# A change to a kernel

A Trainium2 kernel in raw Bass. Each change is traced through the code before it is run; then its result is given, and at the end why.

## The inputs

From the reference program:

~~~python
D_MODEL = 1024
BATCH = 1
SEQ = 256
DEPTH = 2
CTX_LEN = 256
GRID_W = 64
ATTN_WIDTH = D_MODEL // 2
RWKV_WIDTH = D_MODEL - ATTN_WIDTH
ATTN_QK_DIM = 64
ATTN_V_DIM = 2 * ATTN_QK_DIM
ATTN_HEADS = ATTN_WIDTH // ATTN_V_DIM
ROPE_THETA = 10000.0
Q_BLOCK = 128
SUBLN_EPS = 1e-5
RWKV_HEAD = 64
RWKV_HEADS = RWKV_WIDTH // RWKV_HEAD
DECAY_LORA = 32
AAA_LORA = 32
MV_LORA = 32
GATE_LORA = 96
LNX_EPS = 64e-5
IN_SIZES = (ATTN_WIDTH, ATTN_WIDTH, ATTN_WIDTH,
            RWKV_WIDTH, RWKV_WIDTH, RWKV_WIDTH,
            2 * DECAY_LORA, 2 * AAA_LORA, GATE_LORA)
N_IN = sum(IN_SIZES)
D_FF = 2816
N_EXPERTS = 8
TOP_K = 2
D_FF_EXPERT = 3584
NORM_EPS = 1e-6
kernel_name = "hybrid_diffattn_rwkv7_moe_dit"
~~~

The reference program's inputs, by name, type and shape:

~~~text
x: float32 [1, 256, 1024]
c: float32 [1, 1024]
ctx: float32 [1, 256, 1024]
c_ctx: float32 [1024]
ada_w: float32 [2, 1024, 6144]
ada_b: float32 [2, 6144]
norm1_g: float32 [2, 1024]
norm2_g: float32 [2, 1024]
w_in: float32 [2, 1024, 3296]
w_out: float32 [2, 1024, 1024]
diff_lambda: float32 [2, 4, 64]
subln_g: float32 [2, 128]
rwkv_mu: float32 [2, 3, 2, 512]
rwkv_w0: float32 [2, 2, 512]
rwkv_w2: float32 [2, 2, 32, 512]
rwkv_a0: float32 [2, 2, 512]
rwkv_a2: float32 [2, 2, 32, 512]
rwkv_v0: float32 [1, 512]
rwkv_v1: float32 [1, 512, 32]
rwkv_v2: float32 [1, 32, 512]
rwkv_g2: float32 [2, 96, 512]
rwkv_k_k: float32 [2, 512]
rwkv_k_a: float32 [2, 512]
rwkv_r_k: float32 [2, 512]
lnx_w: float32 [2, 512]
lnx_b: float32 [2, 512]
ffn_w1: float32 [1, 1024, 2816]
ffn_w3: float32 [1, 1024, 2816]
ffn_w2: float32 [1, 2816, 1024]
router_w: float32 [1, 1024, 8]
exp_w1: float32 [1, 8, 1024, 3584]
exp_w3: float32 [1, 8, 1024, 3584]
exp_w2: float32 [1, 8, 3584, 1024]
final_g: float32 [1024]
~~~

## The kernel

This version passes the check below. Parts that the changes do not touch are left out, as marked.

~~~python
from contextlib import ExitStack
import itertools
import math
import numpy as np
import concourse.bass as bass
from concourse import mybir
F32 = mybir.dt.float32
F32R = mybir.dt.float32r
I32 = mybir.dt.int32
ALU = mybir.AluOpType
ACT = mybir.ActivationFunctionType
AX = mybir.AxisListType
P = 128
# ... lines 14 to 16 left out
NTOK = CTX + LAT
DEPTH = 2
HALF = 512
CC = HALF // P
QK = 64
# ... lines 22 to 28 left out
CH = 64
NCH = NTOK // CH
LEVELS = 6
STEPS = NCH
N_MT = 8
DECAY = math.exp(-0.5)
NORM_EPS, SUBLN_EPS, LNX_EPS = 1e-6, 1e-5, 64e-5
SLOTS = 128
MAX_ITEMS = N_EXP + (2 * LAT) // (SLOTS + 1)
C_IDENT, C_ONES, C_ONESBD, C_PERM, C_UPPER, C_IOTA = (k * P for k in range(6))
# ... lines 39 to 64 left out
    inv = (10000.0 ** (-np.arange(0, 32, 2, dtype=np.float32) / 32)).astype(np.float32)
# ... lines 66 to 77 left out
    cols, at, tiles = {}, 0, []
    for rows in VEC_TILES:
        first = at
# ... lines 81 to 89 left out
A_COL = A_GAIN + DEPTH * 32
A_H = 4000
A_X = A_H + 4096
A_Z = A_X
A_V = A_Z + 16384
# ... lines 95 to 120 left out
(K_LAM, K_NLAM, K_SUBG, K_MU1, K_KA1, K_EPS, K_WC, K_CS, K_SMALL) = (
    0, 2, 4, 6, 30, 38, 42, 106, 122)
SEQ_END = 138
# ... lines 124 to 127 left out
class Banks:
    def __init__(self, psum, full, free):
        self.psum, self.full, self.free = psum, full, free
        self.uses, self.where, self.turn = [0] * 8, {}, 0
        self.kept = set()
    def take(self, pe, key, bank=None):
        b = self.turn % 8 if bank is None else bank
        while bank is None and b in self.kept:
            b = (b + 1) % 8
        self.turn = b + 1
        if self.uses[b]:
            pe.wait_ge(self.free[b], self.uses[b])
        self.uses[b] += 1
        self.where[key] = (b, self.uses[b])
        return self.psum[b]
    def fill(self, ins, key):
        ins.then_inc(self.full[self.where[key][0]], 1)
    def see(self, eng, key):
        b, n = self.where[key]
        eng.wait_ge(self.full[b], n)
        return self.psum[b]
    def release(self, eng, key):
        eng.sem_inc(self.free[self.where[key][0]], 1)
    def done(self, ins, key):
        ins.then_inc(self.free[self.where[key][0]], 1)
    def released(self, eng, key):
        b, n = self.where[key]
        eng.wait_ge(self.free[b], n)
    def all_free(self, pe):
        for b in range(8):
            if self.uses[b]:
                pe.wait_ge(self.free[b], self.uses[b])
# ... lines 160 to 167 left out
class LoopCount:
# ... lines 169 to 177 left out
    def end(self, n):
        return self.base + n * self.per
def hybrid_backbone(nc, inp, out, vf_dram, x_dram):
    ctx = ExitStack()
    with ctx:
# ... lines 183 to 186 left out
        with nc.sbuf_tensor("tail", [P, ARENA - A_TAIL], F32) as tail:
            pass
        wparts = ctx.enter_context(nc.sbuf_tensor("weight_parts", [P, 2 * PARTS, SLOT2], F32R))
        tparts = ctx.enter_context(nc.sbuf_tensor("token_parts", [P, 2, (DC + D_FFE // P) * SLOTS], F32R))
# ... lines 191 to 194 left out
        psum_all = ctx.enter_context(nc.psum_tensor("ps", [P, 8, 512], F32))
        psum = [psum_all[:, b, :] for b in range(8)]
        named = {}
        def ev(name):
            if name not in named:
                named[name] = ctx.enter_context(nc.semaphore(name))
            return named[name]
        def at(off, *dims):
            n = int(np.prod(dims))
            assert off + n <= A_TAIL or off >= A_TAIL
            v = front[:, off:off + n] if off < A_TAIL else tail[:, off - A_TAIL:off - A_TAIL + n]
            if len(dims) == 2:
                v = v.rearrange("p (a b) -> p a b", a=dims[0])
            if len(dims) == 3:
                v = v.rearrange("p (a b c) -> p a b c", a=dims[0], b=dims[1])
            return v
        banks = Banks(psum, [ev(f"bank_full{b}") for b in range(8)], [ev(f"bank_free{b}") for b in range(8)])
        ring_full = [ev(f"ring_full{k}") for k in range(RING)]
        cols, vec_tiles, n_vec = vector_columns()
        ident, ones, onesbd = at(C_IDENT, P), at(C_ONES, P), at(C_ONESBD, P)
# ... lines 215 to 221 left out
        col = at(A_COL, SEQ_END)
# ... lines 223 to 225 left out
        epsc = {NORM_EPS: col[:, K_EPS:K_EPS + 1], SUBLN_EPS: col[:, K_EPS + 1:K_EPS + 2],
                LNX_EPS: col[:, K_EPS + 2:K_EPS + 3]}
        hT = at(A_H, DC, NTOK)
# ... lines 229 to 231 left out
        def first(l):
            return 0 if l < DEPTH - 1 else CTX
# ... lines 234 to 251 left out
        vT = at(A_V, CC, NTOK)
        bon = at(A_BON, CC, NTOK)
        Za = [at(A_Z + (0 + d) * 2048, CC, NTOK) for d in range(2)]
        Ra = [at(A_Z + (2 + d) * 2048, CC, NTOK) for d in range(2)]
# ... lines 256 to 262 left out
        kinv = at(A_COL + K_SMALL, 16)
        ksq = Ra[1]
        at_chunk = iter(range(A_S, A_S + 34 * NTOK, NTOK))
        both = lambda: at(next(at_chunk), 2, CC, CH)
        def stacked(w):
            first_ = next(at_chunk)
            for _ in range(2 * w // CH - 1):
                next(at_chunk)
            return at(first_, 2, 2 * CC * w)
        GH = [stacked(2 * CH) for _ in range(3)]
        GHT = [[t[:, d].rearrange("p (h c a b) -> p h c a b", h=2, c=CC, a=2) for d in range(2)] for t in GH]
        KBs, VUs = stacked(CH), stacked(CH)
# ... lines 275 to 281 stand in the diff
            return psum_all[:, b:b + 2, 0:w]
        zr = at(A_Z, 4, CC * NTOK)
# ... lines 284 to 304 left out
        flat = tparts.rearrange("p a b -> p (a b)")
# ... lines 306 to 338 left out
        def ring_words(n):
            return A_RING + n % RING * SLOT
# ... lines 341 to 352 left out
        def ada_arrived(eng, u, k):
            _, sem, times = ada_place(u, k)
# ... lines 355 to 364 left out
        def ffn_words(t):
            n = load_at[ffn_key(t)]
            return at(ring_words(n), loads[n][2] * 256)
        held_back = {load_at["wout", l, 2]: l for l in range(DEPTH)}
        asq = [at(ring_words(n), CC, NTOK) for n in sorted(held_back)]
        def ring_view(n):
            _, _, nk, nn = loads[n]
            return at(ring_words(n), nk, nn)
        def ring_wait(pe, key):
            n = load_at[key]
            ring_landed(pe, n)
            return ring_view(n)
        def chunk_of(d, n):
            if d == 0:
                return n
            return 3 - n if n < 4 else 11 - n
        def with_y(l, n):
            return l < DEPTH - 1 or n >= 4
# ... lines 383 to 441 left out
        def _(pe):
            mm = nc.tensor.matmul
            pe.sem_inc(ev("item_pe"), PRIME)
            def product(key, outs, bank=None):
                bank = banks.take(pe, key, bank)
                for view, terms in outs:
                    for n, (a, b) in enumerate(terms):
                        ins = mm(view(bank), a, b, start=(n == 0), stop=(n == len(terms) - 1))
                banks.fill(ins, key)
                return ins
# ... lines 452 to 490 left out
            def norm(tag, n0, sqv, w):
                n_t = w // P
# ... lines 493 to 523 left out
            def project(l):
# ... lines 525 to 546 left out
                def key_spread(hh):
                    pe.wait_ge(ev("kn_inv"), 2 * l + hh + 1)
                    for q in range(2):
                        bank = banks.take(pe, ("ks", l, 2 * hh + q))
                        for t in range(4):
                            for h in range(2):
                                at_ = 8 * q + 2 * t + h
                                ins = mm(bank[CH * h:CH * h + CH, t * P:(t + 1) * P],
                                         kinv[:, at_:at_ + 1].broadcast_to([P, CH]), ident, start=(t == 0), stop=True,
                                         skip_group_check=True)
# ... lines 557 to 630 left out
            def attention(l):
# ... lines 632 to 650 left out
                def outputs(n):
                    s, h, qt = units[n]
                    if qt == 1:
                        banks.released(pe, ("wt", l, n - 1))
                        banks.released(pe, ("wt", l, n))
                        product(("o", l, s, h), [(lambda b: b[:, 0:256],
                                                  [(vtok[:, kt, h * P:(h + 1) * P], WT[(n // 2) % 2][:, kt, :])
                                                   for kt in range(2 if s == 0 else 4)])])
# ... lines 659 to 663 left out
                for n in range(len(units) + 3):
# ... lines 665 to 673 left out
                    if n >= 3:
                        outputs(n - 3)
                    if 2 <= n < len(units) + 2:
                        turned(n - 2)
                    if l == 0 and n >= 3:
# ... lines 679 to 693 stand in the diff
                pe.wait_ge(ev("rates_used"), 8 * (l + 1))
                pe.wait_ge(ev("values_final"), CC * (l + 1))
                def small(key, a, b, to, place, begin=True, end=True):
                    if begin:
                        banks.take(pe, key, to)
                    for cc in range(CC):
                        for d in range(2):
                            for h in range(2):
                                bank, r_out = place(d, h)
                                ins = mm(psum[to + bank][r_out, cc * CH:(cc + 1) * CH], a(d, cc, h), b(d, cc, h),
                                         start=begin and cc == 0, stop=end, skip_group_check=True)
                    if end:
                        banks.fill(ins, key)
                    return ins
                straight = lambda d, h: (d, halves[h])
                crossed = lambda d, h: (d, halves[(h + d) % 2])
                to_stack = lambda d, h: (h, halves[1 - d])
                def after_straight(n, y):
                    k = sum(1 + with_y(l_, n_) for l_ in range(l + 1) for n_ in range(1, STEPS) if (l_, n_) < (l, n))
                    pe.wait_ge(ev("straight"), k + 1 + y)
                def of(tile):
                    return lambda d, cc, h: tile[halves[h], d, cc, :]
                def tokens(arrays, n):
                    def get(d, cc, h):
                        t0 = chunk_of(d, n) * CH
                        return arrays[d][halves[h], cc, t0:t0 + CH]
                    return get
                def gram(n, d):
                    key = "GH", l, n, d
                    banks.take(pe, key, P_OUT)
                    for cc in range(CC):
                        c0 = cc * NTOK + chunk_of(d, n) * CH
                        for h in range(2):
                            r = halves[h]
                            to = psum[P_OUT + h][:, cc * P:(cc + 1) * P].rearrange("p (a b) -> p a b", a=2)
                            kb = KBa[d][r, cc, chunk_of(d, n)].rearrange("p k t -> p (k t)")
                            if with_y(l, n):
                                ins = mm(to, kb, zr[r, d::2, c0:c0 + CH], start=(cc == 0), stop=True,
                                         skip_group_check=True)
                            else:
# ... lines 734 to 747 stand in the diff
                        for cc in range(CC):
                            ins = nc.tensor.transpose(psum[P_OUT + d][:, cc * P:(cc + 1) * P],
                                                      KBa[d][:, cc, chunk_of(d, n)].rearrange("p k t -> p (k t)"),
                                                      ident)
                    banks.fill(ins, ("KB", l, n))
                def level(b, n):
                    pe.wait_ge(ev("mt_ready"), mt_no(l, n, b) + 1)
                    pe.wait_ge(ev("x_ready"), (LEVELS - 1) * (STEPS * l + n) + b)
                    small(("T", l, n, b), of(MT[mt_no(l, n, b) % N_MT]), of(X), P_T, crossed)
                def doubled(b, n):
                    banks.released(pe, ("T", l, n, b))
                    if b > 1:
                        banks.released(pe, ("XT", l, n, b - 1))
# ... lines 761 to 824 stand in the diff
                t0 = first(l)
                wo = {}
                def attention_part(j):
                    w = ring_wait(pe, ("wout", l, j))
                    for q in range(2):
                        c = 2 * j + q
                        wo[c] = banks.take(pe, ("wo", l, c), 4 + c)
# ... lines 832 to 834 left out
                n_t = (NTOK - t0) // P
# ... lines 836 to 844 left out
                def spread(cc, bank):
                    pe.wait_ge(ev("y_inv"), l + 1)
                    bank = banks.take(pe, ("ys", l, cc), bank)
                    for t in range(n_t):
                        for h in range(2):
                            at_ = 8 * cc + 2 * t + h
                            ins = mm(bank[CH * h:CH * h + CH, t0 + t * P:t0 + (t + 1) * P],
                                     yinv[:, at_:at_ + 1].broadcast_to([P, CH]), ident, start=(t == 0), stop=True,
                                     skip_group_check=True)
# ... lines 854 to 870 left out
                for c in range(4):
                    w = ring_wait(pe, ("wout", l, c // 2))
# ... lines 873 to 881 left out
            def w_out(l):
                t0 = first(l)
                for j in range(2, 4):
                    w = ring_wait(pe, ("wout", l, j))
                    for q in range(2):
                        product(("wo", l, 2 * j + q), [
                            (lambda b: b[:, t0:NTOK],
                             [(w[:, k, q * P:(q + 1) * P], hT[:, k, t0:NTOK]) for k in range(DC)])])
                        ada_tile(3 + 2 * l, 2 * (j - 2) + q, 7)
                    used_by[("wout", l, j)] = ("wo", l, 2 * j + 1)
# ... lines 892 to 930 left out
            def route():
# ... lines 932 to 940 left out
                for k in range(DC):
                    pe.wait_ge(ev("h_ready"), DC * norm_no[1, 1] + k + 1)
                    r = slice(32 * (k % 4), 32 * (k % 4) + 32)
                    ins = mm(bank[r, 0:LAT], rw[:, k, :], hT[:, k, CTX:NTOK], start=(k < 4), stop=(k >= 4),
                             skip_group_check=True)
# ... lines 946 to 1096 left out
        def _(act):
# ... lines 1098 to 1100 left out
            def copy_out(key, dst, src, scale=1.0, func=ACT.Copy, bias=0.0):
                bank = banks.see(act, key)
                ins = f_(dst, src(bank), func, bias=bias, scale=scale)
                banks.done(ins, key)
                return ins
            def setup():
# ... lines 1107 to 1127 left out
                f_(col[:, K_SMALL:K_SMALL + 4], col[:, K_SMALL:K_SMALL + 4], ACT.Exp).then_inc(ev("lam_exp"), 1)
# ... lines 1129 to 1132 left out
            def ffn_high(t):
# ... lines 1134 to 1143 left out
                f_(whi[t % PARTS][:, 0:src.shape[-1]], src, ACT.Copy).then_inc(ev("ffn_hi"), 1)
            def norm(tag, c0, sqv, source):
                no = norm_no[tag]
                w = NTOK - c0
                for c in range(DC):
                    source(act, c)
                    f_(sqv[:, c, 0:w], xT[:, c, c0:NTOK], ACT.Square).then_inc(ev("norm_sq"), 1)
# ... lines 1151 to 1172 left out
            def project(l):
# ... lines 1174 to 1180 left out
                def keys(cc):
                    banks.released(act, ("k", l, cc))
                    f_(kk[:, cc], km[:, cc], ACT.Copy, scale=vcol("rwkv_k_k", 4 * l + cc)).then_inc(ev("kk_raw"), 1)
                    f_(ksq[:, cc], km[:, cc], ACT.Square, scale=vcol("rwkv_k_k", 4 * l + cc)
                       ).then_inc(ev("kk_sq"), 1)
                def key_root(hh):
                    banks.released(act, ("kn", l, hh))
                    f_(kinv, kinv, ACT.Sqrt).then_inc(ev("kn_root"), 1)
                def rates(cc):
                    for d in range(2):
                        if cc:
                            act.wait_ge(ev("rates_used"), 8 * l + 2 * (cc - 1) + d + 1)
                        copy_out(("wl", l, cc, d), sigs[2 * d], lambda b: b, func=ACT.Sigmoid,
                                 bias=vcol("rwkv_w0", 8 * l + 4 * d + cc))
                        copy_out(("al", l, cc, d), sigs[2 * d + 1], lambda b: b, func=ACT.Sigmoid,
                                 bias=vcol("rwkv_a0", 8 * l + 4 * d + cc))
                def decays(cc, d):
# ... lines 1198 to 1203 left out
                    f_(inc, inc, ACT.Exp, scale=DECAY).then_inc(ev("growths"), 1)
                    f_(Za[d][:, cc], excl, ACT.Exp, scale=-DECAY)
                    f_(wc[:, d, cc, :], wc[:, d, cc, :], ACT.Exp, scale=-DECAY).then_inc(ev("decays"), 1)
# ... lines 1207 to 1242 left out
                if l == 0:
                    for cc in range(CC):
                        banks.released(act, ("v", l, cc))
                    act.dma_start(vf_dram, vT.rearrange("p a b -> p (a b)")).then_inc(ev("vf_out"), 16)
# ... lines 1247 to 1255 left out
                if l > 0:
                    act.wait_ge(ev("vf_out"), 16)
# ... lines 1258 to 1262 left out
            def attention(l):
                units = [(s, h, qt) for s in streams(l) for h in range(CC) for qt in range(2)]
                for n in range(len(units) + 3):
                    if n < len(units):
                        nk = CTX if units[n][0] == 0 else NTOK
                        act.wait_ge(ev("max_ready"), w_base[l] + n + 1)
                        for m in range(2):
# ... lines 1270 to 1272 left out
                            banks.done(f_(Pm[n % 2][m][:, 0:nk], bank[:, 0:nk], ACT.Exp,
                                          bias=stat[:, n % 2, 2 + m:3 + m], scale=QK ** -0.5,
# ... lines 1275 to 1279 left out
                    if n >= 3 and units[n - 3][2] == 1:
# ... lines 1281 to 1284 left out
                        banks.done(f_(asq[l][:, h, r], bank[:, 0:256], ACT.Square), ("o", l, s, h))
                    if 2 <= n < len(units) + 2:
                        s, h, qt = units[n - 2]
                        kts = 2 if s == 0 else 4
                        copy_out(("wt", l, n - 2), WT[((n - 2) // 2) % 2][:, 0:kts, qt * P:(qt + 1) * P],
                                 lambda b: b[:, 0:kts * P].rearrange("p (a b) -> p a b", a=kts))
                    if (l, n) == (0, 11):
# ... lines 1292 to 1302 stand in the diff
                    copy_out(key, dst.rearrange("p a b c -> p a (b c)"), lambda _: pair(bank))
                def rows_of_u(n):
                    bank = banks.see(act, ("U", l, n))
                    for d in range(2):
                        r = halves[1 - d]
# ... lines 1308 to 1318 stand in the diff
                        act.wait_ge(ev("mt_ready"), mt_no(l, n, 0))
                    for h in range(2):
                        ins = f_(N0[halves[(h + d) % 2], d], GHT[n % 3][d][halves[1 - d], h, :, 0, :], ACT.Copy)
                    ins.then_inc(ev("n0_ready"), 1)
                def exchanged(dst, src):
                    for h in range(2):
                        ins = f_(dst[halves[h], 1].rearrange("p a b -> p (a b)"), src[halves[1 - h]], ACT.Copy)
                    return ins
# ... lines 1327 to 1336 stand in the diff
                    if n > 1:
# ... lines 1338 to 1368 stand in the diff
                act.dma_start(xT.rearrange("p a b -> p (a b)"), x_dram).then_inc(ev("x_back"), 16)
                for cc in range(CC):
                    banks.released(act, ("ym", l, cc))
                    f_(fin[cc][:, t0:NTOK], hT[:, 4 + cc, t0:NTOK], ACT.Square).then_inc(ev("y_sq"), 1)
                bank = banks.see(act, ("yv", l))
                n_t = (NTOK - t0) // P
                banks.done(f_(yinv.rearrange("p (c t) -> p c t", c=CC)[:, :, 0:2 * n_t],
                              bank[:, 0:8 * CC].rearrange("p (c t) -> p c t", c=CC)[:, :, 0:2 * n_t], ACT.Sqrt,
                              bias=epsc[LNX_EPS], scale=1.0 / CH), ("yv", l))
# ... lines 1378 to 1381 left out
            def first_high(m):
                act.wait_ge(ev(f"ring2_full{m}"), 16)
                f_(whi[m], at(A_RING2 + m * SLOT2, SLOT2), ACT.Copy).then_inc(ev("first_hi"), 1)
            def feed_forward():
                def high(part, k):
# ... lines 1387 to 1394 left out
                    f_(ff_parts(k)[0], ff[:, k, :], ACT.Copy).then_inc(ev("ff_hi"), 1)
                for j in range(FC // 2):
# ... lines 1397 to 1399 left out
                    for c in (2 * j, 2 * j + 1):
# ... lines 1401 to 1403 left out
                        f_(ffs[c % 2], bank, ACT.Sigmoid).then_inc(ev("ff_sig"), 1)
# ... lines 1405 to 1413 left out
            def route():
                copy_out("lgt", lgt, lambda b: b[:, 0:LAT])
                for t in range(2):
                    for half in range(2):
                        bank = banks.see(act, ("ht", t, half))
                        f_(htok_parts[0][:, t, half * 512:(half + 1) * 512], bank, ACT.Copy).then_inc(ev("rows_hi"), 1)
                act.wait_ge(ev("gate_in"), 1)
                f_(rt[:, SC + 2:SC + 4], rt[:, SC:SC + 2], ACT.Exp).then_inc(ev("gate_exp"), 1)
# ... lines 1422 to 1425 left out
            def experts():
# ... lines 1427 to 1429 left out
                with act.Fori(0, T) as i:
                    for nme in item_act:
# ... lines 1432 to 1440 left out
                        await_steps(act, i, [("pe", made)] + ([("act", "PC")] if nme[0] == "Y" else []))
                        src = psum[item_bank[made]]
                        fn, scale = ACT.Copy, 1.0
# ... lines 1444 to 1454 left out
                        else:
                            dst, scale = ye[:, k * 512:(k + 1) * 512], rt[:, GCOL:GCOL + 1]
                        f_(dst, src, fn, scale=scale).then_inc(cnt["act"].sem, 1)
            seq = [setup]
# ... lines 1459 to 1470 left out
        def _(dve):
# ... lines 1472 to 1538 left out
            def norm(tag, c0):
                w = NTOK - c0
                banks.released(dve, ("norm", tag))
                v.reciprocal(rnorm[0:w // 4, :], rnorm[0:w // 4, :]).then_inc(ev("norm_inv"), 1)
# ... lines 1543 to 1563 left out
            def project(l):
# ... lines 1565 to 1593 left out
                def key_inverse(hh):
                    dve.wait_ge(ev("kn_root"), 2 * l + hh + 1)
                    v.reciprocal(kinv, kinv).then_inc(ev("kn_inv"), 1)
# ... lines 1597 to 1735 left out
            def chunks(l):
# ... lines 1737 to 1739 left out
                flat = lambda t, d: t[:, d].rearrange("p a b -> p (a b)")
                def gram(n, d, h):
# ... lines 1742 to 1751 left out
                    if h:
                        banks.done(ins, ("GH", l, n, d))
                def level(b, n):
                    banks.see(dve, ("T", l, n, b))
                    banks.done(v.tensor_tensor(T1, pair(P_T).rearrange("p a (b c) -> p a b c", b=CC),
                                               idb.rearrange("p (a b) c -> p a b c", a=2), ALU.add),
# ... lines 1758 to 1765 stand in the diff
                def state(n):
                    banks.see(dve, ("S", l, n))
                    bank = pair(P_SEQ).rearrange("p a (b c) -> p a b c", b=CC)
                    if n == 0:
                        if l:
                            dve.wait_ge(ev("s_ready"), (STEPS - 1) * l)
# ... lines 1772 to 1778 stand in the diff
                    for d in range(2):
                        bank = pair(P_OUT)[:, d].rearrange("p (b c) -> p b c", b=CC)
                        c0 = chunk_of(d, n) * CH
                        y = hT[:, 4:8, c0:c0 + CH]
                        if n % 4 < 2:
                            ins = v.tensor_copy(y, bank)
# ... lines 1785 to 1826 stand in the diff
                        state(n)
                    if inv:
# ... lines 1829 to 1836 stand in the diff
                    chain(v.memset(rw.rearrange("p a b -> p (a b)"), 0.0))
                    dve.sem_inc(ev("router_zero"), 1)
                for cc in range(CC):
                    z = hT[:, 4 + cc, t0:NTOK]
                    bank = banks.see(dve, ("ym", l, cc))
                    banks.done(v.scalar_tensor_tensor(z, bank[:, t0:NTOK], -1.0 / CH, z, ALU.mult, ALU.add),
                               ("ym", l, cc))
                banks.released(dve, ("yv", l))
                n_t = (NTOK - t0) // P
                inv = yinv.rearrange("p (c t) -> p c t", c=CC)[:, :, 0:2 * n_t]
                v.reciprocal(inv, inv).then_inc(ev("y_inv"), 1)
# ... lines 1848 to 1883 left out
            def w_out(l):
                dve.wait_ge(ev("x_back"), 16 * (l + 1))
                def early_low(c):
                    if l == 0 and c in (5, 6):
                        ffn_low(c - 5)
                add_gated(lambda c: ("wo", l, c), l, 16, early_low)
# ... lines 1890 to 1928 left out
            def route():
# ... lines 1930 to 1952 left out
                v.tensor_tensor(f(CHO), f(R1), f(R3), ALU.add).then_inc(ev("chosen"), 1)
# ... lines 1954 to 2000 left out
            def experts():
                T = dve.value_load(idx[0:1, 15:16], min_val=N_EXP, max_val=MAX_ITEMS)
                own = item_cnt["dve"]
                with dve.Fori(0, T) as i:
                    for nme in item_dve:
# ... lines 2006 to 2018 left out
                        elif nme[0] == "U":
                            z = u[:, k * 512:(k + 1) * 512]
                            if nme[1] == "A":
                                await_steps(dve, i, [("act", f"S{k}")])
# ... lines 2023 to 2059 left out
            seq = [setup]
# ... lines 2061 to 2072 left out
        def _(pool):
            g = nc.gpsimd
            chain = Chain(pool, ev("pool_chain"))
            def chunks(l):
                def decay(d, n):
                    return wc[:, d, :, chunk_of(d, n)].unsqueeze(2).broadcast_to([P, CC, CH])
# ... lines 2079 to 2085 stand in the diff
                    if m >= N_MT:
                        l_, n_, b_ = (m - N_MT) // (LEVELS * STEPS), (m - N_MT) // LEVELS % STEPS, (m - N_MT) % LEVELS
                        if b_:
                            banks.see(pool, ("T", l_, n_, b_))
                        else:
                            pool.wait_ge(ev("xt_begun"), STEPS * l_ + n_ + 1)
                    if b == 0:
                        pool.wait_ge(ev("n0_ready"), 2 * (STEPS * l + n) + 2)
                    mk = masks[:, :, 2 + b, :].unsqueeze(2).broadcast_to([P, 2, CC, CH])
                    g.tensor_tensor(MT[m % N_MT], N0, mk, ALU.mult).then_inc(ev("mt_ready"), 1)
                def begun(n):
                    c = STEPS * l + n
                    if c:
                        pool.wait_ge(ev("xt_copied"), c)
                        pool.wait_ge(ev("x_ready"), (LEVELS - 1) * (c - 1) + 1)
                    pool.wait_ge(ev("mt_ready"), mt_no(l, n, 0) + 1)
                    g.tensor_tensor(XI.rearrange("p a b c -> p (a b) c"),
                                    MT[mt_no(l, n, 0) % N_MT].rearrange("p a b c -> p (a b) c"),
                                    idc.unsqueeze(1).broadcast_to([P, 2 * CC, CH]), ALU.add
                                    ).then_inc(ev("xt_begun"), 1)
                for n in range(-2, STEPS):
                    pre = n + 2 < STEPS
                    if pre:
# ... lines 2109 to 2119 stand in the diff
                    pool.wait_ge(ev("h_ready"), DC * norm_no[0, 1] + c + 1)
                    if c % 4 == 0:
                        pool.wait_ge(ev("ada_used"), (DC - 1) * 3 + 5 + c // 4)
                    g.tensor_copy(h_hi[:, c, :], hT[:, c, :]).then_inc(ev("h_hi"), 1)
# ... lines 2124 to 2130 left out
            nop = lambda: None
            seq = [nop]
# ... lines 2133 to 2138 left out
        def _(sp):
            def ring_load(n):
                key, src, nk, nn = loads[n]
                if n >= RING:
                    old = loads[n - RING][0]
                    if old[0] in ("w1", "w3", "w2"):
                        sp.wait_ge(ev("ffn_lo"), [ffn_key(t) for t in range(FFN_TILES)].index(old) + 1)
# ... lines 2146 to 2152 stand in the diff
                n = load_at[key]
                while done[0] <= n:
                    ring_load(done[0])
                    done[0] += 1
            def ada_load(u, k):
# ... lines 2158 to 2176 left out
                _, sem, _ = ada_place(u, k)
# ... lines 2178 to 2184 left out
            def project(l):
# ... lines 2186 to 2202 left out
                load_until(("av0", l))
# ... lines 2204 to 2206 left out
                load_until(("av1", l))
                if l == 0:
# ... lines 2209 to 2216 stand in the diff
                        expert_load(m, 0)
                for k in range(DC):
# ... lines 2219 to 2267 left out
                    sp.dma_start(out[0, t * P:(t + 1) * P, :], out_tile[:, t, :]).then_inc(ev("out_written"), 16)
                sp.wait_ge(ev("out_written"), 32)
# ... lines 2270 to 2276 stand in the diff
                f()
            sp.wait_ge(ev("x_parked"), 16 * DEPTH)
            sp.wait_ge(ev("vf_out"), 16)
_INS = ["x", "c", "ctx", "c_ctx", "ada_w", "ada_b", "norm1_g", "norm2_g", "w_in", "w_out", "diff_lambda", "subln_g",
# ... lines 2281 to 2301 left out
~~~

## The check

Each version is built for the chip and then run in the instruction-level simulator with its race detector on. The run must end, and the outputs must be finite and agree with the reference within bounds. A version can fail by a data race, a semaphore race, a deadlock, NaN or inf, wrong values, a read of memory that it has not written, or a refusal by the build. The simulator fills memory that was never written with NaN and refuses most reads of bytes that still belong to an earlier tile.

## Change 1, to the kernel above

~~~diff
--- before.py
+++ after.py
@@ -275,7 +275,9 @@
         KB, VU = ([t[:, d].rearrange("p (c h k) -> p c h k", c=CC, h=2) for d in range(2)] for t in (KBs, VUs))
         XT = [both() for _ in range(2)]
         MT = [both() for _ in range(N_MT)]
-        N0, X, XI, T1, RHS, S, SP = (both() for _ in range(7))
+        N0, X, XI, T1, RHS, SP = (both() for _ in range(6))
+        S = [both() for _ in range(2)]
+        vrows = at(A_V, 4, HALF)
         P_T, P_X, P_SEQ, P_OUT = 0, 2, 4, 6
         halves = slice(0, CH), slice(CH, P)
         def pair(b, w=CC * CH):
@@ -679,15 +681,30 @@
                         ada_tile(1 + (n - 3) // DC, (n - 3) % DC)
                     if (l, n) == (0, 13):
                         ada_turn(1)
-            def attention_norms(l):
+            def attention_sums(l):
+                t0 = first(l)
                 banks.turn = 0
                 if l == 0:
                     ada_turn(2)
                 for h in range(CC):
                     for s in streams(l):
                         banks.released(pe, ("o", l, s, h))
-                    t0 = first(l)
-                    product(("on", l, h), [(lambda b: b[:, t0:NTOK], [(ones, asq[l][:, h, t0:NTOK])])])
+                bank = banks.take(pe, ("on", l), 1)
+                for h in range(CC):
+                    for t in range((NTOK - t0) // P):
+                        ins = mm(bank[:, 4 * h + t:4 * h + t + 1], asq[l][:, h, t0 + t * P:t0 + (t + 1) * P],
+                                 ones[:, 0:1], start=(h == 0 and t == 0), stop=True, skip_group_check=True)
+                banks.fill(ins, ("on", l))
+            def attention_spread(l):
+                t0 = first(l)
+                pe.wait_ge(ev("att_inv"), l + 1)
+                for h in range(CC):
+                    bank = banks.take(pe, ("os", l, h), h)
+                    for t in range((NTOK - t0) // P):
+                        ins = mm(bank[:, t0 + t * P:t0 + (t + 1) * P],
+                                 kinv[:, 4 * h + t:4 * h + t + 1].broadcast_to([P, P]), ident, start=(t == 0), stop=True,
+                                 skip_group_check=True)
+                    banks.fill(ins, ("os", l, h))
             def chunks(l):
                 for b in (P_OUT, P_OUT + 1):
                     pe.wait_ge(banks.free[b], banks.uses[b])
@@ -734,14 +751,12 @@
                                 ins = mm(to[:, 0], kb, zr[r, d, c0:c0 + CH], start=(cc == 0), stop=True,
                                          skip_group_check=True)
                     banks.fill(ins, key)
-                def values_turned(n):
-                    banks.take(pe, ("VT", l, n), P_SEQ)
-                    for d in range(2):
-                        t0 = chunk_of(d, n) // 2 * P
+                def values_turned():
+                    for t in range(4):
+                        bank = banks.take(pe, ("vr", l, t), 2 + t)
                         for cc in range(CC):
-                            ins = nc.tensor.transpose(psum[P_SEQ + d][:, cc * P:(cc + 1) * P], vT[:, cc, t0:t0 + P],
-                                                      ident)
-                    banks.fill(ins, ("VT", l, n))
+                            ins = nc.tensor.transpose(bank[:, cc * P:(cc + 1) * P], vT[:, cc, t * P:(t + 1) * P], ident)
+                        banks.fill(ins, ("vr", l, t))
                 def keys_turned(n):
                     banks.take(pe, ("KB", l, n), P_OUT)
                     for d in range(2):
@@ -761,64 +776,66 @@
                     else:
                         pe.wait_ge(ev("xt_copied"), STEPS * l + n + 1)
                     small(("XT", l, n, b), of(T1), of(XT[n % 2]), P_X, crossed)
-                for n in range(-2, STEPS):
-                    if n == -1:
-                        banks.all_free(pe)
-                    inv, seq_, pre = 0 <= n + 1 < STEPS, n >= 0, n + 2 < STEPS
+                gram(0, 0)
+                values_turned()
+                attention_sums(l)
+                gram(0, 1)
+                attention_spread(l)
+                banks.all_free(pe)
+                for n in range(-1, STEPS):
+                    inv, seq_, pre = n + 1 < STEPS, n >= 0, n + 2 < STEPS
                     m, y = n % 2, seq_ and with_y(l, n)
                     if inv:
                         level(1, n + 1)
+                    if n > 0:
+                        pe.wait_ge(ev("s_ready"), (STEPS - 1) * l + n)
+                        small(("R", l, n), tokens(Za, n), of(S[m]), P_SEQ, straight, end=False
+                              ).then_inc(ev("straight"), 1)
+                    if inv:
+                        doubled(1, n + 1)
                     if pre:
                         gram(n + 2, 0)
-                    if n == -2:
-                        attention_norms(l)
                     if inv:
-                        doubled(1, n + 1)
+                        level(2, n + 1)
                     if seq_:
-                        if n > 0:
-                            pe.wait_ge(ev("s_ready"), (STEPS - 1) * l + n)
-                            small(("R", l, n), tokens(Za, n), of(S), P_SEQ, straight, end=False
-                                  ).then_inc(ev("straight"), 1)
-                        banks.released(pe, ("VT", l, n))
+                        pe.wait_ge(ev("v_rows"), 32 * (STEPS * l + n + 1))
                         if n > 0:
                             after_straight(n, 0)
                         small(("R", l, n), lambda d, cc, h: GHT[n % 3][d][halves[d], h, cc, 0, :],
                               lambda d, cc, h: VU[d][halves[d], cc, h, :], P_SEQ, straight, begin=n == 0)
                     if inv:
-                        level(2, n + 1)
+                        doubled(2, n + 1)
                     if pre:
                         gram(n + 2, 1)
                     if inv:
-                        doubled(2, n + 1)
+                        level(3, n + 1)
                     if seq_:
                         banks.released(pe, ("R", l, n))
                         banks.released(pe, ("XT", l, n, LEVELS - 1))
                         small(("U", l, n), of(XT[m]), of(RHS), P_SEQ, to_stack)
                     if inv:
-                        level(3, n + 1)
+                        doubled(3, n + 1)
+                        keys_turned(n + 1)
+                        level(4, n + 1)
+                    if seq_:
+                        banks.released(pe, ("U", l, n))
+                    if seq_ and n < STEPS - 1:
+                        banks.released(pe, ("KB", l, n))
+                        small(("S", l, n), lambda d, cc, h: KB[d][:, cc, h, :], lambda d, cc, h: VU[d][:, cc, h, :],
+                              P_SEQ, straight)
+                    if inv:
+                        doubled(4, n + 1)
                     if y and n > 0:
-                        small(("Y", l, n), of(S), tokens(Ra, n), P_OUT, straight, end=False
+                        small(("Y", l, n), of(S[m]), tokens(Ra, n), P_OUT, straight, end=False
                               ).then_inc(ev("straight"), 1)
                     if inv:
-                        doubled(3, n + 1)
-                    if seq_:
-                        banks.released(pe, ("U", l, n))
+                        level(5, n + 1)
                     if y:
                         if n > 0:
                             after_straight(n, 1)
                         small(("Y", l, n), lambda d, cc, h: VU[d][:, cc, h, :],
                               lambda d, cc, h: GHT[n % 3][d][:, h, cc, 1, :], P_OUT, straight, begin=n == 0)
                     if inv:
-                        level(4, n + 1)
-                    if seq_ and n < STEPS - 1:
-                        banks.released(pe, ("KB", l, n))
-                        small(("S", l, n), lambda d, cc, h: KB[d][:, cc, h, :], lambda d, cc, h: VU[d][:, cc, h, :],
-                              P_SEQ, straight)
-                    if inv:
-                        doubled(4, n + 1)
-                        keys_turned(n + 1)
-                        level(5, n + 1)
-                        values_turned(n + 1)
                         doubled(5, n + 1)
                 banks.released(pe, ("Y", l, STEPS - 1))
             def finish(l):
@@ -1292,11 +1309,6 @@
                         ada_row(1)
                     elif (l, n) == (0, 18):
                         ada_row(2)
-            def attention_norms(l):
-                t0 = first(l)
-                for h in range(CC):
-                    copy_out(("on", l, h), asq[l][:, h, t0:NTOK], lambda b: b[:, t0:NTOK], func=ACT.Sqrt,
-                             bias=epsc[SUBLN_EPS], scale=1.0 / P)
             def chunks(l):
                 def out_of(key, dst):
                     bank = banks.where[key][0]
@@ -1308,11 +1320,16 @@
                         ins = f_(VU[d][r].rearrange("p c h k -> p h c k"),
                                  pair(P_SEQ)[r].rearrange("p h (c k) -> p h c k", c=CC), ACT.Copy)
                     banks.done(ins, ("U", l, n))
-                def rows_of_v(n):
-                    banks.see(act, ("VT", l, n))
-                    for d in range(2):
-                        ins = f_(VUs[halves[d], d], psum[P_SEQ + d][halves[chunk_of(d, n) % 2], :], ACT.Copy)
-                    banks.done(ins, ("VT", l, n))
+                def value_rows(t):
+                    if l == 0:
+                        act.wait_ge(ev("vf_out"), 16)
+                    banks.see(act, ("vr", l, 3))
+                    copy_out(("vr", l, t), vrows[:, t, :], lambda b: b)
+                def attention_root():
+                    copy_out(("on", l), kinv, lambda b: b[:, 0:16], func=ACT.Sqrt, bias=epsc[SUBLN_EPS], scale=1.0 / P)
+                def keys_copied(n):
+                    act.wait_ge(ev("kb_half"), STEPS * l + n + 1)
+                    copy_out(("KB", l, n), KBs[:, 1], lambda _: psum[P_OUT + 1])
                 def removal(n, d):
                     banks.released(act, ("GH", l, n, d))
                     if d == 0 and (l, n) > (0, 0):
@@ -1327,10 +1344,8 @@
                 def doubled(b, n):
                     bank = banks.see(act, ("XT", l, n, b))
                     if b < LEVELS - 1:
-                        act.wait_ge(ev("x0_ready"), (LEVELS - 2) * (STEPS * l + n) + b)
+                        act.wait_ge(ev("x_ready"), (LEVELS - 1) * (STEPS * l + n) + b + 1)
                     f_(XT[n % 2][:, 0].rearrange("p a b -> p (a b)"), pair(P_X)[:, 0], ACT.Copy)
-                    if b < LEVELS - 1:
-                        act.wait_ge(ev("x_ready"), (LEVELS - 1) * (STEPS * l + n) + b + 1)
                     banks.done(exchanged(XT[n % 2], pair(P_X)[:, 1]), ("XT", l, n, b))
                 def begun(n):
                     act.wait_ge(ev("xt_begun"), STEPS * l + n + 1)
@@ -1338,31 +1353,34 @@
                         banks.see(act, ("U", l, n - 2))
                     f_(XT[n % 2][:, 0], XI[:, 0], ACT.Copy)
                     exchanged(XT[n % 2], XI[:, 1].rearrange("p a b -> p (a b)")).then_inc(ev("xt_copied"), 1)
-                for n in range(-2, STEPS):
-                    inv, pre = 0 <= n + 1 < STEPS, n + 2 < STEPS
+                removal(0, 0)
+                attention_root()
+                value_rows(0)
+                value_rows(1)
+                removal(0, 1)
+                begun(0)
+                for n in range(-1, STEPS):
+                    inv, pre = n + 1 < STEPS, n + 2 < STEPS
                     if inv:
                         doubled(1, n + 1)
                     if n >= 0:
                         out_of(("R", l, n), RHS)
+                    if inv:
+                        doubled(2, n + 1)
                     if pre:
                         removal(n + 2, 0)
-                    if inv:
-                        doubled(2, n + 1)
                     if n >= 0:
                         rows_of_u(n)
                     if pre:
                         removal(n + 2, 1)
-                    if n == -2:
-                        attention_norms(l)
                     if inv:
                         doubled(3, n + 1)
+                        keys_copied(n + 1)
                         doubled(4, n + 1)
                     if pre:
                         begun(n + 2)
                     if inv:
-                        copy_out(("KB", l, n + 1), KBs, lambda _: pair(P_OUT, 512))
                         doubled(5, n + 1)
-                        rows_of_v(n + 1)
             def finish(l):
                 t0 = first(l)
                 banks.see(act, ("R", l, STEPS - 1))
@@ -1758,8 +1776,7 @@
                                ("T", l, n, b))
                 def doubled(b, n):
                     banks.see(dve, ("XT", l, n, b))
-                    v.transpose(flat(X, 0), pair(P_X)[:, 0]).then_inc(ev("x0_ready"), 1)
-                    v.transpose(flat(X, 1), pair(P_X)[:, 1]).then_inc(ev("x_ready"), 1)
+                    v.transpose(X.rearrange("p a b c -> p a (b c)"), pair(P_X)).then_inc(ev("x_ready"), 1)
                 def first_turn(n):
                     dve.wait_ge(ev("xt_begun"), STEPS * l + n + 1)
                     v.transpose(every(X), every(XI)).then_inc(ev("x_ready"), 1)
@@ -1772,7 +1789,7 @@
                         ins = v.tensor_copy(SP, bank)
                     else:
                         dve.wait_ge(ev("s_ready"), (STEPS - 1) * l + n)
-                        ins = v.tensor_tensor(SP, S, bank, ALU.add)
+                        ins = v.tensor_tensor(SP, S[n % 2], bank, ALU.add)
                     banks.done(ins, ("S", l, n))
                 def outputs(n):
                     banks.see(dve, ("Y", l, n))
@@ -1785,42 +1802,48 @@
                         else:
                             ins = v.tensor_tensor(y, y, bank, ALU.add)
                     banks.done(ins, ("Y", l, n))
-                width = (NTOK - t0) // P
-                roots = iter([(h, t) for h in range(CC) for t in range(width)])
-                def attention_root():
-                    h, t = next(roots, (None, None))
-                    if h is None:
-                        return
-                    root = asq[l][:, h, t0 + t * P:t0 + (t + 1) * P]
-                    v.reciprocal(root, root).then_inc(ev("roots"), 1)
-                    if t == width - 1:
-                        root, z = asq[l][:, h, t0:NTOK], hT[:, h, t0:NTOK]
-                        dve.wait_ge(ev("roots"), (4 * CC if l else 0) + (h + 1) * width)
-                        v.scalar_tensor_tensor(z, z, col[:, K_SUBG + l:K_SUBG + l + 1], root, ALU.mult, ALU.mult
-                                               ).then_inc(ev("att_normed"), 1)
-                for n in range(-2, STEPS):
-                    inv, pre = 0 <= n + 1 < STEPS, n + 2 < STEPS
-                    if n == -1:
-                        for h in range(CC):
-                            banks.released(dve, ("on", l, h))
-                        if l == 0:
-                            modulation(2)
-                    for b in range(1, 3):
+                def attention_inverse():
+                    banks.released(dve, ("on", l))
+                    v.reciprocal(kinv, kinv).then_inc(ev("att_inv"), 1)
+                def attention_scaled(h):
+                    bank = banks.see(dve, ("os", l, h))
+                    z = hT[:, h, t0:NTOK]
+                    banks.done(v.scalar_tensor_tensor(z, z, col[:, K_SUBG + l:K_SUBG + l + 1], bank[:, t0:NTOK], ALU.mult,
+                                                      ALU.mult), ("os", l, h))
+                def value_rows(t):
+                    if l == 0:
+                        dve.wait_ge(ev("vf_out"), 16)
+                    banks.see(dve, ("vr", l, 3))
+                    bank = banks.see(dve, ("vr", l, t))
+                    banks.done(v.tensor_copy(vrows[:, t, :], bank), ("vr", l, t))
+                def keys_copied(n):
+                    banks.see(dve, ("KB", l, n))
+                    v.tensor_copy(KBs[:, 0], psum[P_OUT]).then_inc(ev("kb_half"), 1)
+                for h in range(2):
+                    gram(0, 0, h)
+                attention_inverse()
+                for h in range(2):
+                    gram(0, 1, h)
+                value_rows(2)
+                value_rows(3)
+                if l == 0:
+                    modulation(2)
+                for h in range(CC):
+                    attention_scaled(h)
+                first_turn(0)
+                for n in range(-1, STEPS):
+                    inv, pre = n + 1 < STEPS, n + 2 < STEPS
+                    for b in range(1, 4):
                         if inv:
                             level(b, n + 1)
-                        if pre:
-                            gram(n + 2, b - 1, 0)
+                        if pre and b > 1:
+                            gram(n + 2, b - 2, 1)
                         if inv:
                             doubled(b, n + 1)
-                        if pre:
-                            gram(n + 2, b - 1, 1)
+                        if pre and b < 3:
+                            gram(n + 2, b - 1, 0)
                     if inv:
-                        level(3, n + 1)
-                        attention_root()
-                        doubled(3, n + 1)
-                    if n >= 0 and with_y(l, n):
-                        outputs(n)
-                    if inv:
+                        keys_copied(n + 1)
                         level(4, n + 1)
                         doubled(4, n + 1)
                     if 0 <= n < STEPS - 1:
@@ -1829,8 +1852,8 @@
                         level(5, n + 1)
                     if pre:
                         first_turn(n + 2)
-                    if inv:
-                        attention_root()
+                    if n >= 0 and with_y(l, n):
+                        outputs(n)
             def finish(l):
                 t0 = first(l)
                 if l == DEPTH - 1:
@@ -2079,7 +2102,7 @@
                 def decayed(n):
                     banks.released(pool, ("S", l, n))
                     for d in range(2):
-                        ins = g.tensor_tensor(S[:, d], SP[:, d], decay(d, n), ALU.mult)
+                        ins = g.tensor_tensor(S[(n + 1) % 2][:, d], SP[:, d], decay(d, n), ALU.mult)
                     ins.then_inc(ev("s_ready"), 1)
                 def level_mask(n, b):
                     m = mt_no(l, n, b)
@@ -2109,11 +2132,10 @@
                         level_mask(n + 2, 0)
                         begun(n + 2)
                         level_mask(n + 2, 1)
-                        level_mask(n + 2, 2)
                     if 0 <= n < STEPS - 1:
                         decayed(n)
                     if pre:
-                        for b in range(3, LEVELS):
+                        for b in range(2, LEVELS):
                             level_mask(n + 2, b)
             def feed_forward():
                 for c in range(DC):
@@ -2146,7 +2168,7 @@
                     else:
                         banks.see(sp, used_by[old])
                 if n in held_back:
-                    sp.wait_ge(ev("att_normed"), CC * (held_back[n] + 1))
+                    banks.released(sp, ("on", held_back[n]))
                 sp.dma_start(ring_view(n), src).then_inc(ring_full[ring_place(n)[0]], 16)
             done = [0]
             def load_until(key):
@@ -2209,8 +2231,17 @@
                     for u in (1, 2):
                         for k in range(DC):
                             ada_load(u, k)
+            def chunks(l):
+                load_until(("wout", l, 2))
+                for t in range(4):
+                    banks.released(sp, ("vr", l, t))
+                for n in range(STEPS):
+                    if n:
+                        banks.see(sp, ("Y" if with_y(l, n - 1) else "S", l, n - 1))
+                    for d in range(2):
+                        c = chunk_of(d, n)
+                        sp.dma_start(VUs[halves[d], d], vrows[halves[c % 2], c // 2, :]).then_inc(ev("v_rows"), 16)
             def w_out(l):
-                load_until(("wout", l, 2))
                 if l == DEPTH - 1:
                     banks.see(sp, ("Y", l, STEPS - 1))
                     for m in range(2):
@@ -2270,7 +2301,7 @@
             nop = lambda: None
             seq = [setup]
             for l in range(DEPTH):
-                seq += [nop, lambda l=l: project(l), nop, nop, nop, nop, lambda l=l: w_out(l)]
+                seq += [nop, lambda l=l: project(l), nop, lambda l=l: chunks(l), nop, lambda l=l: w_out(l)]
                 seq += [nop, feed_forward] if l == 0 else [nop, route, experts]
             seq += [nop, final]
             for f in seq:
~~~

### Trace

1. Hunks in order.
   - 275: S becomes two buffers, and `vrows` is laid over vT at A_V.
   - 679: `attention_norms` is split into sums (bank 1) and spread (banks 0 to 3), using kinv and `att_inv`.
   - 734: `values_turned` runs once per layer into banks 2 to 5.
   - 761: the PE trip order is rewritten; `keys_turned(n + 1)` moves ahead of the S product.
   - 1292, 1308, 1327, 1338: ACT gets `value_rows`, `attention_root` and half of `keys_copied`, and loses `rows_of_v`.
   - 1758, 1772, 1785, 1829: DVE merges the X transpose, copies the other half of KBs (`kb_half`), and scales the attention heads from PSUM.
   - 2079, 2109: Pool writes `S[(n + 1) % 2]`, and the masks are reordered.
   - 2146, 2209, 2270: SP waits for "on" instead of `att_normed`, and DMAs value rows into VUs (`v_rows`).

2. Arena space. Each chunk is 512 words and the iterator holds 34.
   - GH: 3 × 4 = 12. KBs and VUs: 4, so 16. XT: 18. MT: 26.
   - Six singles bring 32, and two S buffers bring 34.
   - Exactly 34 are taken, so the iterator does not run out. Whether other code places something in the last chunk is on left-out lines.

3. Does `vrows` overwrite vT too early? Both hold 2048 words.
   - Each copier first runs `banks.see(..., ("vr", l, 3))`, so all sixteen transposes have completed; PE completes in program order by the Trainium skill's TensorE page.
   - At l = 0 both copiers wait `vf_out` ≥ 16, so the DRAM store has read vT.
   - Closed for the printed readers.

4. Do the VUs DMAs overwrite rows still in use, or share a count wrongly?
   - Trip n issues two DMAs, 32 counts, and PE waits `32 * (STEPS * l + n + 1)`: 32 at n = 0, 128 at n = 3, 256 at n = 7, and 512 at the end of layer 1. Both must have landed.
   - For n > 0, SP first sees Y(n-1), or S(n-1) where there is no Y. Y follows R and S on PE, so every reader of the old rows is complete.
   - For d = 0 the DMA fills partitions 0 to 63, and ACT's U rows go to the other half.
   - Closed by that `banks.see`.

5. Does the attention prologue lock?
   - PE: GH(0,0), vr, on, GH(0,1), then `att_inv`.
   - DVE: gram(0,0), wait "on" freed, reciprocal, gram(0,1). ACT: removal(0,0), root, rows 0 and 1, removal(0,1).
   - GH(0,1) needs GH(0,0) freed by DVE, and that has been queued first. "os" at banks 2 and 3 needs vr 0 and 1 freed by ACT, which precede `removal(0, 1)`.
   - No cycle in the printed waits.

6. `attention_root` in layer 1: t0 = 256, so two columns per head are written, 4h and 4h + 1, yet `bank[:, 0:16]` is read whole.
   - Columns 4h + 2 and 4h + 3 hold what bank 1 last had. The printed "yv" code restricts its read with `0:2 * n_t`.
   - A negative stale number under Sqrt could give NaN in kinv.
   - `attention_spread` uses only t = 0 and 1, so that column would not spread. The prior contents are on left-out lines. This stays possible, in layer 1 only.

7. S with two buffers: in trip n, R and Y read `S[n % 2]`, while Pool writes `S[(n + 1) % 2]` after S(n) is released.
   - The older readers of that buffer are R and Y of n - 1, issued on PE before S(n), which Pool's release waits behind.
   - Closed.

8. X transpose: one instruction now covers both P_X banks and increments `x_ready` once.
   - ACT waits `(LEVELS - 1) * (STEPS * l + n) + b + 1` before it reads either bank, so DVE and ACT do not meet in them.
   - The counts still run first_turn 1, then b = 1..4 up to 5 per step.
   - Closed.

9. KBs. `KBs, VUs = stacked(CH), stacked(CH)` gives a single buffer, and KB is a view of it. The new order in PE's trip n is:
   - `keys_turned(n + 1)`, `level(4, n + 1)`, then
   - `banks.released(pe, ("U", l, n))`, `banks.released(pe, ("KB", l, n))`, and `small(("S", l, n), lambda d, cc, h: KB[d][:, cc, h, :], ...)`.

   At n = -1, `keys_turned(0)` fills bank 6, and DVE and ACT copy step 0's keys to KBs. At n = 0, `keys_turned(1)` is issued and fills bank 6's semaphore before S(0) is issued. S(0) must read step 0's keys. Can the copy of step 1 begin before S(0) has read?

10. The DVE side: after `doubled(3, 1)` comes `keys_copied(1)`, which has one wait, `banks.see(dve, ("KB", l, n))`, and then `v.tensor_copy(KBs[:, 0], psum[P_OUT])`.
   - The DVE wait on S(0) stands in `state(0)`, after `doubled(4, 1)`, so later on that queue.
   - Earlier waits (T and XT of levels 1 to 3, GH) concern PE instructions issued before S(0). None implies S(0).

11. The ACT side: `keys_copied` waits `kb_half` ≥ 2 and sees KB(0,1), then writes `KBs[:, 1]`.
   - Before it stand R(0), `rows_of_u(0)` and `doubled(3, 1)`; S(0) follows all of these on PE. No wait for S(0).

12. Does PE supply the order from its own side?
   - `banks.released(pe, ("KB", l, n))` at n = 0 asks for step 0's release, which orders only the older copy.
   - `level(4, 1)` waits `x_ready` ≥ 9, met by DVE's `doubled(3, 1)`, before the copy; its mask wait is Pool's.
   - The U(0) release comes from ACT's `rows_of_u(0)`, also before the copy.
   - So DVE's write of `KBs[:, 0]` and S(0)'s read as stationary operand have no edge either way. ACT's write of `KBs[:, 1]` is the same.
   - The Trainium skill's overview says that engines run in parallel and synchronize only through semaphores. In the old order S(n) preceded `keys_turned(n + 1)` on PE, so seeing KB(n + 1) implied S(n) complete; the move removes that edge.
   - This repeats for n = 0 to 6 in each layer.

13. Weighing: the missing edge on KBs exists on every schedule and is met first in layer 0 at n = 0. The stale columns of step 6 come only in layer 1 and may be harmless. If the copy wins, S(0) also uses step 1's keys, but the race detector should report the unordered pair before any output comparison. The forecast is a data race on KBs between the key copy of step n + 1 and the state product of step n.

Verdict before the run: it fails with a data race (chance of passing: 4 in 100).

### Result

The version failed with a data race.

~~~text
RaceCondition: Single-core race (core 0)
READ(tail) without proper synchronization with prior op WRITE(tail) which is DVE instruction #376, but this READ is only synchronized with DVE instructions through #375.
Prior Instruction I-12802 : DVE TensorCopy wait:S[bank_full6]>=28 out=[dt.float32@tail_set+9216:[[26624, 128], [1, 512]]] in=[dt.float32@ps_set+3072:[[4096, 128], [1, 512]]]  update:S[kb_half]++1
Current Instruction I-1442 :  PE Matmult wait:S[bank_free4]>=25 out=[dt.float32@ps_set+2048:[[4096, 64], [1, 64]]] in=[dt.float32@tail_set+10240:[[26624, 128], [1, 64]], dt.float32@tail_set+9216:[[26624, 128], [1, 64]]] start_tensor_calc=True stop_tensor_calc=True tile_size=(128, 64) tile_position=(0, 0) 
~~~

## Trying a fix

Steps 9 to 12 found this fault. The message's DVE write at tail 9216 is `KBs[:, 0]`, copied from bank 6. The PE read at 9216 and 10240, written to bank 4, is S(n). DVE #375, the last one ordered, is `doubled(3, n + 1)`'s transpose.

~~~diff
--- before.py
+++ after.py
@@ -1819,4 +1819,6 @@
                 def keys_copied(n):
                     banks.see(dve, ("KB", l, n))
+                    if n:
+                        banks.see(dve, ("S", l, n - 1))
                     v.tensor_copy(KBs[:, 0], psum[P_OUT]).then_inc(ev("kb_half"), 1)
                 for h in range(2):
~~~

DVE now copies step n's keys only after S(n - 1) has completed; ACT's half follows through `kb_half`. No cycle arises: before S(n - 1), PE needs U and KB releases, value rows, masks and `x_ready` from `doubled(3, n)`, all independent of this copy. `bank_full4` cannot advance until DVE later releases S. Arena space is unchanged. The remaining risks are layer 1's stale square-root columns and a race that the first stop hid. Chance of passing: 79 in 100.

The patched version stopped with an error in the simulator.

~~~text
AssertionError: Valid range for Sqrt on the Scalar Engine is [0.0, 3.32306998946229e35], got -3.7226993e-5
~~~

### A second try, on top of the first

The race is gone, and the fault left possible in step 6 now shows. The message names only Sqrt and the value -3.7226993e-5, not the instruction or layer, so its place comes from the code. In layer 1 `first(l)` is 256, so `attention_sums` writes two columns per head: 0, 1, 4, 5, 8, 9, 12 and 13. `attention_root` roots all 16 columns of bank 1. The other eight hold earlier bank data, which can be negative; a sum of squares divided by 128 plus 1e-5 cannot. In layer 0 all 16 columns are sums. The line at fault is the one that reads `b[:, 0:16]`. The root must take only written columns, as the "yv" code does, and the reciprocal in `attention_inverse` needs the same bound.

~~~diff
--- before.py
+++ after.py
@@ -1327,5 +1327,8 @@
                     copy_out(("vr", l, t), vrows[:, t, :], lambda b: b)
                 def attention_root():
-                    copy_out(("on", l), kinv, lambda b: b[:, 0:16], func=ACT.Sqrt, bias=epsc[SUBLN_EPS], scale=1.0 / P)
+                    n_t = (NTOK - first(l)) // P
+                    copy_out(("on", l), kinv.rearrange("p (c t) -> p c t", c=CC)[:, :, 0:n_t],
+                             lambda b: b[:, 0:16].rearrange("p (c t) -> p c t", c=CC)[:, :, 0:n_t],
+                             func=ACT.Sqrt, bias=epsc[SUBLN_EPS], scale=1.0 / P)
                 def keys_copied(n):
                     act.wait_ge(ev("kb_half"), STEPS * l + n + 1)
@@ -1805,5 +1808,6 @@
                 def attention_inverse():
                     banks.released(dve, ("on", l))
-                    v.reciprocal(kinv, kinv).then_inc(ev("att_inv"), 1)
+                    inv = kinv.rearrange("p (c t) -> p c t", c=CC)[:, :, 0:(NTOK - t0) // P]
+                    v.reciprocal(inv, inv).then_inc(ev("att_inv"), 1)
                 def attention_scaled(h):
                     bank = banks.see(dve, ("os", l, h))
~~~

With `n_t` equal to 2 in layer 1, the root and the reciprocal touch exactly the columns that `attention_sums` writes and `attention_spread` reads. In layer 0 the bound is 4, so all 16 columns remain covered. The views follow the printed `yinv` pattern, and no wait, count or arena allocation changes. What remains is a fault in layer 1's later chunks, which the Sqrt stop may have hidden; the recounted waits make that unlikely. Chance of passing: 86 in 100.

The patched version passed the check.

The pass confirms that ordering the key copy behind the state product and bounding the root and the reciprocal suffice in the check; the patched version was not run on a chip. The wait cures the KBs race with the order a single buffer needs, and gives up overlapping that copy with S(n). "the reciprocal in `attention_inverse` needs the same bound" is unproven: `attention_spread` reads none of the extra columns, and no run tested that hunk alone. The bound on the root changes no value that `attention_spread` reads, so for the printed readers it only removes an operation that the check refuses. Which product left the negative number in bank 1 stands on left-out lines.

## Why change 1 failed

Before the change, S(n) preceded `keys_turned(n + 1)` on PE, so the wait for KB(n + 1) in the copier, which was then ACT for both halves, also covered the last read of KBs. The rule is the Trainium skill's: engines run in parallel and synchronize only through semaphores. A chip could mix in the next step's keys, so it could be harmed too (not run).

The second rule is that the check refuses a Sqrt input outside the function's range, even where no later reader uses the result. Columns that this pass did not write may hold such an input.

The trace in hindsight. The forecast of a data race was right. Steps 9 to 12 decided it: PE order, the single wait in DVE's `keys_copied`, and no edge from S(0). Recounted: 34 chunks, `x_ready` 9, `kb_half` 2, and pairs n = 0 to 6 all hold. That n = 0 is met first is likely, since the message prints no step; ACT's half of the race is likewise not in the message. Step 6 left a fault possible, and it became the second stop once the race was cured: the simulator refused a negative Sqrt input before any NaN could arise. That message prints no layer, but the pass with the columns bounded agrees with layer 1. Step 13 thought those columns perhaps harmless; for the spread values they are, but not for the check. Step 7 named too few readers: `state(n - 1)` on DVE also reads the buffer that Pool overwrites after S(n). Its conclusion stands, because DVE's release of S(n) comes after that read on the same queue. Step 2 left other users of the last chunk open; the patched version takes the same 34 chunks and passed.

To carry over. When a reorder issues the producer of the next step's data ahead of the last reader of a single buffer, check whether the copier's wait still implies that reader has completed, or whether the old issue order was the only protection. When a pass writes fewer columns in one layer, check what the other columns hold before a function with a limited input range runs over them, and bound it where they may be out of range.
